# A change to a kernel

A Trainium2 kernel in raw Bass. Each change is traced through the code before it is run; then its result is given, and at the end why.

## The inputs

From the reference program:

~~~python
D_MODEL = 1024
BATCH = 1
SEQ = 256
DEPTH = 2
ATTN_WIDTH = D_MODEL // 2
HEAD_DIM = 64
N_ATTN_HEADS = ATTN_WIDTH // HEAD_DIM
DILATED_PATTERNS = ((128, 1), (512, 4), (2048, 16))
REL_BUCKETS = 32
REL_MAX_DISTANCE = 1024
SSM_WIDTH = D_MODEL - ATTN_WIDTH
SSM_GROUP = 16
SSM_GROUPS = SSM_WIDTH // SSM_GROUP
SSM_STATE = 64
STEP_MIN = 1e-3
STEP_MAX = 1e-1
PEER_HEADS = 8
PEER_KEYS = 128
PEER_EXPERTS = PEER_KEYS * PEER_KEYS
PEER_QUERY_DIM = 128
PEER_TOPK = 16
PEER_CHUNK = 128
EPS = 1e-6
NEG_INF = -1e30
kernel_name = "hybrid_dilated_attn_s5_peer_encoder"
_drawn_inputs = setup_inputs
def setup_inputs(seed: int = 0) -> dict:
    key = jax.random.key(seed)
    ks = jax.random.split(key, 24)
    f32 = jnp.float32
    def nrm(k, shape, scale):
        return jax.random.normal(k, shape, f32) * scale
    mix_in = 3 * ATTN_WIDTH + SSM_WIDTH
    ssm_shape = (DEPTH, 2, SSM_GROUPS, SSM_STATE)
    return {
        "x": nrm(ks[0], (BATCH, SEQ, D_MODEL), 1.0),
        "w_in": nrm(ks[1], (DEPTH, D_MODEL, mix_in), D_MODEL ** -0.5),
        "w_out": nrm(ks[2], (DEPTH, D_MODEL, D_MODEL), D_MODEL ** -0.5),
        "rel_bias": nrm(ks[3], (REL_BUCKETS, N_ATTN_HEADS), 0.5),
        "g_attn": 1.0 + nrm(ks[4], (DEPTH, ATTN_WIDTH), 0.05),
        "g_ssm": 1.0 + nrm(ks[5], (DEPTH, SSM_WIDTH), 0.05),
        "norm_mix": 1.0 + nrm(ks[6], (DEPTH, D_MODEL), 0.05),
        "norm_ffn": 1.0 + nrm(ks[7], (DEPTH, D_MODEL), 0.05),
        "lam_re": -0.5 + nrm(ks[8], ssm_shape, 0.01),
        "lam_im": math.pi * jnp.arange(SSM_STATE, dtype=f32) + nrm(ks[9], ssm_shape, 0.01),
        "log_step": jax.random.uniform(ks[10], (DEPTH, 2, SSM_GROUPS), f32,
                                       minval=math.log(STEP_MIN), maxval=math.log(STEP_MAX)),
        "b_re": nrm(ks[11], (DEPTH, 2, SSM_GROUPS, SSM_STATE, SSM_GROUP), (2 * SSM_GROUP) ** -0.5),
        "b_im": nrm(ks[12], (DEPTH, 2, SSM_GROUPS, SSM_STATE, SSM_GROUP), (2 * SSM_GROUP) ** -0.5),
        "c_re": nrm(ks[13], (DEPTH, 2, SSM_GROUPS, SSM_GROUP, SSM_STATE), (2 * SSM_STATE) ** -0.5),
        "c_im": nrm(ks[14], (DEPTH, 2, SSM_GROUPS, SSM_GROUP, SSM_STATE), (2 * SSM_STATE) ** -0.5),
        "d_skip": nrm(ks[15], (DEPTH, SSM_WIDTH), 1.0),
        "w_glu": nrm(ks[16], (DEPTH, SSM_WIDTH, 2 * SSM_WIDTH), SSM_WIDTH ** -0.5),
        "w_query": nrm(ks[17], (DEPTH, D_MODEL, PEER_HEADS * PEER_QUERY_DIM), D_MODEL ** -0.5),
        "sub_keys": nrm(ks[18], (DEPTH, 2, PEER_HEADS, PEER_KEYS, PEER_QUERY_DIM // 2),
                         (PEER_QUERY_DIM // 2) ** -0.5),
        "expert_u": nrm(ks[19], (DEPTH, PEER_EXPERTS, D_MODEL), D_MODEL ** -0.5),
        "expert_v": nrm(ks[20], (DEPTH, PEER_EXPERTS, D_MODEL), PEER_HEADS ** -0.5),
        "norm_final": 1.0 + nrm(ks[21], (D_MODEL,), 0.05),
    }
def setup_inputs(seed=0):
    import zlib
    import numpy as np
    out = dict(_drawn_inputs(seed))
    spreads = {}
    factors = {}
    for name, (base, spread) in spreads.items():
        noise = np.random.default_rng([zlib.crc32(name.encode()), seed]).standard_normal(out[name].shape)
        drawn = base * np.exp(spread * noise) if base else spread * noise
        out[name] = __import__('jax').numpy.asarray(drawn.astype(out[name].dtype))
    for name, factor in factors.items():
        out[name] = (out[name] * factor).astype(out[name].dtype)
    return out
~~~

## The kernel

This version passes the check below. Parts that the changes do not touch are left out, as marked.

~~~python
import concourse.bass as bass
from concourse import mybir
from contextlib import ExitStack
F32 = mybir.dt.float32
F32R = mybir.dt.float32r
U32 = mybir.dt.uint32
ALU = mybir.AluOpType
ACT = mybir.ActivationFunctionType
AX = mybir.AxisListType
P = 128
D = 1024
S = 256
DEPTH = 2
AW = 512
HD = 64
NH = 8
NQ = 4
# ... lines 18 to 23 stand in the diff
EPS = 1e-6
ROUND = 12582912.0
# ... lines 26 to 48 left out
def encoder(nc, x, w_in, w_out, w_glu, w_query, keys, expert_u, expert_v, rel_bias, gains,
            norm_final, ssm_par, ssm_b, ssm_c, consts, bucket_rows, out):
    ctx = ExitStack()
    with ctx:
        def sb(name, shape, dt=F32):
            return ctx.enter_context(nc.sbuf_tensor(name, shape, dt))
# ... lines 55 to 61 left out
        g_mix, g_ffn, g_cat, d_skip = gain[:, 0:8], gain[:, 8:16], gain[:, 16:24], gain[:, 24:28]
# ... lines 63 to 69 left out
        w_hl = [sb(f"w_hl{i}", [P, 2, S], F32R) for i in range(2)]
        u_raw = [sb(f"u_raw{i}", [P, DC, P]) for i in range(2)]
        v_raw_all = sb("v_raw", [P, 2 * D])
# ... lines 73 to 78 stand in the diff
                for rows in (w_hl[0][:, :, :], w_hl[1][:, :, :], act_w[:, :, :])]
        early_hl = [u_hl[0][:, :, :, :], u_hl[1][:, :, :, :]] + [
            v_hl[i][:, :, :].rearrange("p r (k n) -> p r k n", k=DC) for i in range(2)]
        iota_ps_cols = slice(S, S + PK)
        early_raw = [u_raw[i][:, :, :].rearrange("p k n -> p (k n)") for i in range(2)] + v_raw
        arena = sb("arena", [P, PK * S])
        gates = arena[:, :].rearrange("p (c t) -> p c t", t=S)
        at = [0]
        def take(words):
            at[0] += words
            assert at[0] <= PK * S
            return arena[:, at[0] - words:at[0]]
# ... lines 91 to 100 left out
        attn = take(TT * AW).rearrange("p (a n) -> p a n", a=TT)
        bias_f = take(NH * 3 * P)
        FIRST_READ = -(-at[0] // S)
        bias = bias_f.rearrange("p (h n) -> p h n", h=NH)
        big = at[0]
        tab = take(2 * NT * S).rearrange("p (s n t) -> p s n t", s=2, n=NT)
        turn_f = take(2 * 2 * S)
        turn = turn_f.rearrange("p (s r t) -> p s r t", s=2, r=2)
# ... lines 109 to 122 stand in the diff
        angle_t = probs_f.rearrange("p (n j) -> p n j", j=32)
        pT = take(2 * S).rearrange("p (s a t) -> p s a t", s=2, a=TT)
        yT = take(4 * S).rearrange("p (k t) -> p k t", k=4)
        ysum = take(2 * S).rearrange("p (s t) -> p s t", s=2)
        angle = take(NQ * NT * 32).rearrange("p (n j) -> p n j", j=32)
        par = take(3 * 32).rearrange("p (k n) -> p k n", k=3)
        sm = take(24 * 32).rearrange("p (k n) -> p k n", k=24)
        stat = take(32)
# ... lines 131 to 159 left out
        xb = xs
        gfin = arena[:, TT * D:TT * D + D]
# ... lines 162 to 167 stand in the diff
        s_const = sem("s_const")
        s_memset = sem("s_memset")
# ... lines 170 to 177 left out
        s_bias = sem("s_bias")
        s_layer = sem("s_layer")
# ... lines 180 to 185 left out
        s_p2 = sem("s_p2")
# ... lines 187 to 192 left out
        s_b_ld = [sem(f"s_b_ld{i}") for i in range(2)]
        s_c_ld = sem("s_c_ld")
        s_c_tmp = sem("s_c_tmp")
        s_proj = sem("s_proj")
        s_u_sb = sem("s_u_sb")
        s_qk_sb = sem("s_qk_sb")
        s_v_sb = sem("s_v_sb")
        s_turns = sem("s_turns")
        s_tab = sem("s_tab")
        s_c = sem("s_c")
        s_bu = sem("s_bu")
        s_pp = sem("s_pp")
        s_drive = sem("s_drive")
        s_state = sem("s_state")
        s_outs = sem("s_outs")
        s_outc = sem("s_outc")
        s_y = sem("s_y")
        s_ysum = sem("s_ysum")
        s_yT = sem("s_yT")
        s_score = sem("s_score")
        s_max = sem("s_max")
        s_exp = sem("s_exp")
        s_ptr = sem("s_ptr")
        s_pT = sem("s_pT")
        s_pv = sem("s_pv")
        s_attn = sem("s_attn")
# ... lines 219 to 248 left out
        s_u_ld = [sem(f"s_u_ld{i}") for i in range(2)]
        s_v_ld = [sem(f"s_v_ld{i}") for i in range(2)]
        s_vu_ld = [sem(f"s_vu_ld{i}") for i in range(2)]
        s_uv_ld = [sem(f"s_uv_ld{i}") for i in range(2)]
        s_u_hi = sem("s_u_hi")
        s_v_hi = sem("s_v_hi")
        s_u_lo = sem("s_u_lo")
        s_v_lo = sem("s_v_lo")
        s_u_mm = sem("s_u_mm")
        s_v_mm = sem("s_v_mm")
        s_gelu = sem("s_gelu")
# ... lines 260 to 265 left out
        def col(ap, i, n=1):
            return ap[:, bass.ds(i, n)]
        def over(ap, n):
            return ap.unsqueeze(1).broadcast_to([ap.shape[0], n, ap.shape[1]])
        @block.sync
        def _(sp):
# ... lines 272 to 278 left out
            def load_u(l, c, s):
                sp.dma_start(u_raw[s][:, :, :], expert_u[bass.ds(l * PK + c, 1), :, :]
                             .rearrange("o p n -> (o p) n").rearrange("p (k n) -> p k n", k=DC)).then_inc(s_u_ld[s], 16)
# ... lines 282 to 310 left out
            def layer(l, more):
# ... lines 312 to 314 left out
                with sp.Fori(0, NQ - 1) as q:
# ... lines 316 to 321 left out
                    sp.sem_inc(s_w_free, 1)
                    load_w(it + 1, 0, 2, s_w_qk)
                    sp.wait_ge(s_c_tmp, 1 + it + 1)
# ... lines 325 to 327 left out
                load_b(l * NQ + NQ - 1, 0)
                load_b(l * NQ + NQ - 1, 1)
# ... lines 330 to 344 stand in the diff
                    ih = l * PH + h
                    sp.dma_start(wq_slot[:, s, :, :], w_query[bass.ds(ih, 1), :, :]
                                 .rearrange("o p n -> (o p) n").rearrange("p (k n) -> p k n", k=DC))\
# ... lines 348 to 350 left out
                def next_u(c, s):
                    sp.wait_ge(s_u_lo, l * PK + c - 1)
# ... lines 353 to 402 left out
                with sp.Fori(0, (PK - EARLY - AHEAD - 10) // 2) as i:
                    for s in range(2):
                        next_v(i * 2 + s + EARLY + 10, s)
# ... lines 406 to 419 stand in the diff
            sp.wait_ge(s_layer, 1 + DEPTH)
            sp.dma_start(gfin, norm_final.partition_broadcast(P)).then_inc(s_gfin, 16)
# ... lines 422 to 425 left out
        def _(pe):
# ... lines 427 to 431 left out
            def transposes(src, a, sem_done):
# ... lines 433 to 437 left out
            with pe.Fori(0, DEPTH) as l:
# ... lines 439 to 442 left out
                def project(q, kind, lo, hi):
                    it = l * NQ + q
                    if lo == 0 and kind == 3:
                        pe.wait_ge(s_w_u, 16 * (it + 1))
                        pe.wait_ge(s_v_sb, 1 + it)
                    if lo == 0 and kind == 0:
                        pe.wait_ge(s_w_qk, 16 * (it + 1))
                        pe.wait_ge(s_qk_sb, 1 + it)
                    if lo == 0 and kind == 2:
                        pe.wait_ge(s_w_v, 16 * (it + 1))
                        pe.wait_ge(s_u_sb, it + 1)
                    if kind == 2:
                        for a in range(lo, hi):
                            for k in range(DC):
                                m = pe.matmul(ps[:, 1, a * P:(a + 1) * P], hT[:, k, a * P:(a + 1) * P],
                                              w_slot[:, 2, k, :], start=(k == 0), stop=(k == DC - 1))
                    else:
                        bank, o = {3: (1, S), 0: (0, 0), 1: (0, S)}[kind]
                        for k in range(lo, hi):
                            m = pe.matmul(ps[:, bank, o:o + S], w_slot[:, kind, k, :], hT[:, k, :],
# ... lines 463 to 500 stand in the diff
                                      kT[head * HD:(head + 1) * HD, :], start=False, stop=True)
                    m.then_inc(s_score, 1)
                def prob_transposes(q, head):
                    it = l * NQ + q
                    pe.wait_ge(s_exp, it * 2 + head + 1)
                    pe.wait_ge(s_pT, 1 + it * 2 + head)
# ... lines 507 to 513 stand in the diff
                    it = l * NQ + q
                    pe.wait_ge(s_v_sb, 1 + it + 1)
                    pe.wait_ge(s_pT, 1 + it * 2 + head + 1)
                    for a in range(TT):
                        s = 2 * head + a
                        for b in range(TT):
                            m = pe.matmul(ps[:, 2, s * HD:(s + 1) * HD], pT[:, a, b, :],
                                          v_sb[:, b, head * HD:(head + 1) * HD],
# ... lines 522 to 554 stand in the diff
                for a in range(TT):
                    for half in range(2):
# ... lines 557 to 582 left out
                def up(c, hl, bank, o):
                    n = l * PK + c
                    pe.wait_ge(s_u_lo, n + 1)
                    terms = ((0, 0), (0, 1), (1, 0))
# ... lines 587 to 681 left out
        def _(act):
            AHEAD_BANK = (6, 6, 7, 7, 4, 4, 5, 5)
            AHEAD_HALF = (0, 1, 0, 1, 0, 1, 0, 1)
            def fenced(func=ACT.Copy):
                act.activation(fence[0:1, 0:1], fence[0:1, 1:2], func)
# ... lines 687 to 696 left out
            with act.Fori(0, DEPTH) as l:
                table_of(ACT.Sqrt)
                act.wait_ge(s_layer, 1 + l)
                for a in range(TT):
# ... lines 701 to 703 left out
                    act.activation(stat[:, 2 + a:3 + a], stat[:, a:a + 1], ACT.Sqrt, bias=eps_c,
                                   scale=1.0 / D).then_inc(s_rms, 1)
                act.wait_ge(s_par, 16 * (l + 1))
                act.activation(sm[:, 0, :], par[:, 2, :], ACT.Exp).then_inc(s_p1, 1)
                act.wait_ge(s_p2, l + 1)
                act.activation(sm[:, 3, :], sm[:, 2, :], ACT.Exp)
                act.activation(sm[:, 9, :], sm[:, 7, :], ACT.Sin, scale=TWO_PI_BELOW)
                act.activation(sm[:, 8, :], sm[:, 7, :], ACT.Abs)
# ... lines 712 to 720 stand in the diff
                    act.activation(tab[:, 1, tiles, :], tab[:, 1, tiles, :], ACT.Sin, scale=-TWO_PI_BELOW,
                                   bias=half_pi_c).then_inc(s_tab, 1)
                def copy_u(q):
                    act.drain()
# ... lines 725 to 731 stand in the diff
                    act.activation(qT, ps[:, 0, 0:S], ACT.Copy, scale=HD ** -0.5)
                    act.activation(kT, ps[:, 0, S:2 * S], ACT.Copy).then_inc(s_qk_sb, 1)
                def copy_v(q):
                    act.wait_ge(s_proj, 3 + 3 * (l * NQ + q) + 3)
                    act.wait_ge(s_pv, 1 + l * NQ + q)
                    act.activation(v_sb, ps[:, 1, 0:S].rearrange("p (a n) -> p a n", a=TT), ACT.Copy)\
                        .then_inc(s_v_sb, 1)
# ... lines 739 to 784 stand in the diff
                for a in range(TT):
# ... lines 786 to 792 left out
                    act.activation(stat[:, 20 + 2 * a:22 + 2 * a], stat[:, 16 + 2 * a:18 + 2 * a], ACT.Sqrt,
                                   bias=eps_c, scale=1.0 / AW).then_inc(s_rms, 1)
                def high_u(c, s, nth):
                    act.wait_ge(s_u_ld[s], 16 * (l * U_LD + nth + 1))
                    act.wait_ge(s_u_mm, 2 + l * PK + c - 1)
                    act.activation(u_hl[s][:, 0, :, :], u_raw[s][:, :, :], ACT.Copy).then_inc(s_u_hi, 1)
# ... lines 799 to 894 left out
                def late(i, j, ups):
# ... lines 896 to 909 left out
            act.wait_ge(s_layer, 1 + DEPTH)
# ... lines 911 to 915 left out
            act.activation(stat[:, 2:4], stat[:, 0:2], ACT.Sqrt, bias=eps_c, scale=1.0 / D).then_inc(s_rms, 1)
        @block.vector
        def _(dve):
            dve.memset(rel_sb, 1.0).then_inc(s_relones, 1)
            dve.memset(fence[:, :], 0.0)
            dve.memset(eps_c, EPS)
# ... lines 922 to 933 stand in the diff
                return dve.tensor_tensor(o, a, b, op)
            with dve.Fori(0, DEPTH) as l:
# ... lines 936 to 941 left out
                def gained(dst, a, g, transposed, count, done):
                    for j in range(2):
                        dve.wait_ge(transposed, count + 2 * a + j + 1)
                        tt(dst[:, 4 * j:4 * j + 4, a * P:(a + 1) * P],
                           ps[:, 2 * a + j, :].rearrange("p (c t) -> p c t", c=4),
                           g[:, 4 * j:4 * j + 4].unsqueeze(2).broadcast_to([P, 4, P]), ALU.mult).then_inc(done, 1)
# ... lines 948 to 953 left out
                theta, sig, mag, turns, whole, phi = (sm[:, i, :] for i in (1, 2, 3, 4, 5, 7))
# ... lines 955 to 975 left out
                n_all = NQ * NT
# ... lines 977 to 983 left out
                tt(angle, angle, angle_t, ALU.subtract)
                dve.drain()
# ... lines 986 to 1000 stand in the diff
                    dve.drain()
                    tt(tab[:, 0, tiles, :], tab[:, 0, tiles, :], tab[:, 1, tiles, :], ALU.subtract)\
                        .then_inc(s_turns, 1)
                def two(j, n):
# ... lines 1005 to 1012 stand in the diff
                    tt(turn[:, s, :, :], src, two(1, n), ALU.mult)
                    tt(turn2[:, s, :, :], src, two(0, n), ALU.mult).then_inc(s_pp, 1)
# ... lines 1015 to 1065 stand in the diff
                f_re, f_im, nf_re, nf_im = (sm[:, i, :] for i in (17, 18, 19, 20))
                tt(re, mag, cos, ALU.mult)
                tt(im, mag, sin, ALU.mult)
# ... lines 1069 to 1087 left out
                dve.tensor_scalar(nf_re, f_re, -1.0, None, ALU.mult)
                dve.drain()
# ... lines 1090 to 1099 stand in the diff
                    dve.wait_ge(s_rms, 6 * l + 2 + a + 1)
                    r = 20 + 2 * a
                    dve.reciprocal(stat[:, r:r + 2], stat[:, r:r + 2])
# ... lines 1103 to 1106 left out
                def add_x(a, half):
                    dve.wait_ge(s_wo, 4 * l + 2 * a + half + 1)
# ... lines 1109 to 1266 left out
        def _(pool):
            def tt(o, a, b, op):
                return pool.tensor_tensor(o, a, b, op)
            def low_early(l, c, k):
                pool.wait_ge(s_u_hi, l * PK + c + 1)
                tt(early_hl[k][:, 1, :, :], early_raw[k].rearrange("p (k n) -> p k n", k=DC),
                   early_hl[k][:, 0, :, :].bitcast(F32), ALU.subtract).then_inc(s_u_lo, 1)
            def low_ahead(l, j):
                pool.wait_ge(s_u_hi, l * PK + EARLY + j + 1)
                tt(early_hl[j % 4][:, 1, :, :], u_raw[j % 2][:, :, :],
                   early_hl[j % 4][:, 0, :, :].bitcast(F32), ALU.subtract).then_inc(s_u_lo, 1)
            with pool.Fori(0, DEPTH) as l:
# ... lines 1279 to 1285 stand in the diff
                    pool.wait_ge(s_c_ld, 16 * (it + 1))
                    pool.wait_ge(s_c, 1 + it)
                    tt(fence[:, 3:4], fence[:, 4:5], fence[:, 4:5], ALU.add)
                    tt(c_tmp[:, 0, :, :], cre, f(17), ALU.mult)
                    tt(c_tmp[:, 1, :, :], cim, f(18), ALU.mult)
                    tt(c_tmp[:, 2, :, :], cre, f(20), ALU.mult)
                    tt(c_tmp[:, 3, :, :], cim, f(19), ALU.mult)
                    pool.drain()
                    tt(c_tmp[:, 0, :, :], c_tmp[:, 0, :, :], c_tmp[:, 1, :, :], ALU.subtract)
                    tt(c_tmp[:, 2, :, :], c_tmp[:, 2, :, :], c_tmp[:, 3, :, :], ALU.add).then_inc(s_c_tmp, 1)
                def drives(q, n):
                    s, it = n % 2, l * NQ + q
                    pool.wait_ge(s_pp, 2 + it * NT + n + 1)
                    pool.wait_ge(s_state, 2 * (it * NT + n) + 2)
                    tt(drive[:, s, 0, :], turn[:, s, 0, :], turn2[:, s, 1, :], ALU.add)
                    tt(drive[:, s, 1, :], turn[:, s, 1, :], turn2[:, s, 0, :], ALU.subtract).then_inc(s_drive, 1)
                def turn_out(q, n):
# ... lines 1303 to 1324 stand in the diff
                for j in range(4):
                    low_ahead(l, j)
                pool.wait_ge(s_selT, l + 1)
                low_after = {2: 4, 6: 5, 14: 6, 24: 7}
                for t in range(N_BATCH):
                    pool.wait_ge(s_hot1, l * N_BATCH + t + 1)
                    tt(hot1[t % BATCHES], hot1[t % BATCHES], sel_T[:, 2, t * HOT:(t + 1) * HOT].unsqueeze(2)
                       .broadcast_to([P, HOT, PK]), ALU.mult).then_inc(s_gated, 1)
                    if t in low_after:
                        low_ahead(l, low_after[t])
def kernel(x, w_in, w_out, rel_bias, g_attn, g_ssm, norm_mix, norm_ffn, lam_re, lam_im, log_step,
# ... lines 1336 to 1340 left out
    L = DEPTH
# ... lines 1342 to 1351 left out
    a_v = lay(expert_v, (L, PK, PK, D), (0, 1, 2, 3), (L * PK, PK, D))
    a_gain = np.ascontiguousarray(np.concatenate(
# ... lines 1354 to 1371 stand in the diff
    a_const[:, 0:P] = np.eye(P)
    a_const[:, P:2 * P] = np.eye(P)[::-1]
# ... lines 1374 to 1399 left out
~~~

## The check

Each version is built for the chip and then run in the instruction-level simulator with its race detector on. The run must end, and the outputs must be finite and agree with the reference within bounds. A version can fail by a data race, a semaphore race, a deadlock, NaN or inf, wrong values, a read of memory that it has not written, or a refusal by the build. The simulator fills memory that was never written with NaN and refuses most reads of bytes that still belong to an earlier tile.

## Change 1, to the kernel above

~~~diff
--- before.py
+++ after.py
@@ -18,6 +18,7 @@
 DC = D // P
 TT = S // P
 NT = 8
+PAIRS = NT // 2
 PH = 8
 PK = 128
 TOPK = 16
@@ -73,6 +74,7 @@
         v_raw = [v_raw_all[:, i * D:(i + 1) * D] for i in range(2)]
         u_all = v_raw_all[:, :].rearrange("p (q r t) -> p q r t", q=NQ, r=2)
         act_w = sb("act_w", [P, 2, S])
+        c_more = sb("c_more", [P, 3, NT, 32])
         hot1 = [v_raw[b // 2][:, b % 2 * HOT * PK:(b % 2 + 1) * HOT * PK].rearrange("p (j n) -> p j n", j=HOT)
                 for b in range(BATCHES)]
         hot2 = [rows.rearrange("p r t -> p (r t)").rearrange("p (j n) -> p j n", j=HOT)
@@ -109,14 +111,18 @@
         turn2 = take(2 * 2 * S).rearrange("p (s r t) -> p s r t", s=2, r=2)
         drive = take(2 * 2 * S).rearrange("p (s r t) -> p s r t", s=2, r=2)
         state = take(2 * 2 * S).rearrange("p (s r t) -> p s r t", s=2, r=2)
-        outc = take(2 * 2 * S).rearrange("p (s r t) -> p s r t", s=2, r=2)
-        outs = take(2 * 2 * S).rearrange("p (s r t) -> p s r t", s=2, r=2)
+        outc_a = take(2 * 2 * S).rearrange("p (s r t) -> p s r t", s=2, r=2)
+        outs_a = take(2 * 2 * S).rearrange("p (s r t) -> p s r t", s=2, r=2)
+        outc_b, outs_b = (u_raw[i][:, :, :].rearrange("p k n -> p (k n)").rearrange("p (s r t) -> p s r t", s=2, r=2)
+                          for i in range(2))
+        outc = [outc_a[:, 0, :, :], outc_a[:, 1, :, :], outc_b[:, 0, :, :], outc_b[:, 1, :, :]]
+        outs = [outs_a[:, 0, :, :], outs_a[:, 1, :, :], outs_b[:, 0, :, :], outs_b[:, 1, :, :]]
         w_out_sb = arena[:, big:big + DC * D].rearrange("p (k n) -> p k n", k=DC)
         xn = arena[:, big + DC * D:big + DC * D + TT * D].rearrange("p (a n) -> p a n", a=TT)
         b_f = take(NT * 2 * P)
         b_sb = b_f.rearrange("p (n r m) -> p n r m", n=NT, r=2)
         mixT = b_f.rearrange("p (k t) -> p k t", k=DC)
-        c_sb = take(3 * NT * 32).rearrange("p (j n m) -> p j n m", j=3, n=NT)
+        c_sb0 = take(3 * NT * 32).rearrange("p (j n m) -> p j n m", j=3, n=NT)
         probs_f = take(4 * S)
         probs = probs_f.rearrange("p (s t) -> p s t", s=4)
         c_tmp = take(4 * NT * 32).rearrange("p (j n m) -> p j n m", j=4, n=NT)
@@ -162,6 +168,9 @@
         rows_sb = sel_T[0:33, 0:2, :].rearrange("p k t -> p (k t)")
         rel_sb = sel_T[0:33, 2, 0:NH]
         toep_sb = act_w[0:NH, :, :].rearrange("p k t -> p (k t)")
+        c_sb = [c_sb0, c_more[:, :, :, :]]
+        SCORE_BANK = (2, 4)
+        MAG_BANK = 3
         ps = ctx.enter_context(nc.psum_tensor("ps", [P, 8, 512], F32))
         toep_d = nc.dram_tensor("toep_scratch", [NH, TOEP], F32, kind="Internal")
         x_d = nc.dram_tensor("x_scratch", [P, TT * D], F32, kind="Internal")
@@ -330,15 +339,15 @@
                 sp.wait_ge(s_proj, 3 + (l + 1) * 3 * NQ)
                 sp.dma_start(w_glu_sb, w_glu[bass.ds(l, 1), :, :].rearrange("o p n -> (o p) n")
                              .rearrange("p (k n) -> p k n", k=4)).then_inc(s_wglu, 16)
-                sp.wait_ge(s_y, 2 + (l + 1) * NT * NQ)
+                sp.wait_ge(s_y, 4 + (l + 1) * NT * NQ)
                 sp.dma_start(w_out_sb, w_out[bass.ds(l, 1), :, :].rearrange("o p n -> (o p) n")
                              .rearrange("p (k n) -> p k n", k=DC)).then_inc(s_wout, 16)
                 def first_u(k):
                     sp.dma_start(early_raw[k], expert_u[bass.ds(l * PK + k, 1), :, :]
-                                 .rearrange("o p n -> (o p) n")).then_inc(s_uv_ld[k - 2], 16)
+                                 .rearrange("o p n -> (o p) n")).then_inc(s_u_ld[k] if k < 2 else s_uv_ld[k - 2], 16)
                 sp.wait_ge(s_ysum, 1 + NQ * (l + 1))
-                first_u(2)
-                first_u(3)
+                for k in range(4):
+                    first_u(k)
                 sp.wait_ge(s_x1, TT * (l + 1))
                 sp.dma_start(x_d.ap(), xs_f).then_inc(s_spill, 16)
                 def load_head(h, s):
@@ -406,14 +415,8 @@
                         next_u(i * 2 + s + EARLY + AHEAD + 10, s)
                 for c in range(PK - AHEAD, PK):
                     next_v(c, c % 2)
-                if more:
-                    for s in range(2):
-                        sp.wait_ge(s_u_lo, (l + 1) * PK)
-                        load_u(l + 1, s, s)
             for part in range(4):
                 first_load(0, part)
-            for s in range(2):
-                load_u(0, s, s)
             with sp.Fori(0, DEPTH - 1) as l:
                 layer(l, True)
             layer(DEPTH - 1, False)
@@ -463,38 +466,41 @@
                                           start=(k == 0), stop=(k == DC - 1))
                     if hi == (TT if kind == 2 else DC) and kind != 0:
                         m.then_inc(s_proj, 1)
-                def b_product(q, n):
+                def b_pair(q, p):
+                    it, half = l * NQ + q, p // 2
+                    if p % 2 == 0:
+                        pe.wait_ge(s_b_ld[half], 16 * (it + 1))
+                    if p == 0:
+                        pe.wait_ge(s_u_sb, it + 1)
+                    pe.wait_ge(s_pp, it * NT + 2 * p + 2)
+                    for r in range(2):
+                        for n in (2 * p, 2 * p + 1):
+                            rows = slice(32 * (n % 4), 32 * (n % 4) + 32)
+                            m = pe.matmul(ps[:, 5 + n % 2, r * S:(r + 1) * S], b_sb[rows, n, r, :],
+                                          u_all[rows, q, n // 4, :], start=True, stop=True)
+                            if r:
+                                m.then_inc(s_bu, 1)
+                def c_pair(q, p):
                     it = l * NQ + q
-                    if n % 4 == 0:
-                        pe.wait_ge(s_b_ld[n // 4 % 2], 16 * (it + n // NT + 1))
-                    if n % NT == 0:
-                        pe.wait_ge(s_u_sb, it + n // NT + 1)
-                    pe.wait_ge(s_pp, it * NT + n + 1)
-                    for r in range(2):
-                        m = pe.matmul(ps[:, 5 + n % 2, r * S:(r + 1) * S], b_sb[:, n % NT, r, :],
-                                      u_all[:, bass.ds(q + n // NT, 1), n % 2, :].rearrange("p o t -> p (o t)"),
-                                      start=True, stop=True)
-                    m.then_inc(s_bu, 1)
-                def c_product(q, n):
-                    it = l * NQ + q
-                    if n % NT == 0:
-                        pe.wait_ge(s_ysum, 1 + it + n // NT)
-                        pe.wait_ge(s_c, 1 + it + n // NT + 1)
-                    pe.wait_ge(s_outc, 1 + it * NT + n + 1)
-                    pe.wait_ge(s_outs, it * NT + n + 1)
-                    k, o = n % NT // 2, (n % 2) * S
-                    terms = ((0, outc[:, n % 2, 0, :]), (1, outs[:, n % 2, 1, :]),
-                             (2, outs[:, n % 2, 0, :]), (2, outc[:, n % 2, 1, :]))
-                    for j, (kind, rhs) in enumerate(terms):
-                        m = pe.matmul(ps[32 * k:32 * k + 32, 7, o:o + S], c_sb[:, kind, n % NT, :], rhs,
-                                      start=(j == 0), stop=(j == 3))
-                    m.then_inc(s_y, 1)
+                    if p == 0:
+                        pe.wait_ge(s_ysum, 1 + it)
+                        pe.wait_ge(s_c, 1 + it + 1)
+                    pe.wait_ge(s_outc, 2 + it * NT + 2 * p + 2)
+                    pe.wait_ge(s_outs, 2 + it * NT + 2 * p + 2)
+                    for j, (kind, part) in enumerate(((0, 0), (1, 1), (2, 0), (2, 1))):
+                        for n in (2 * p, 2 * p + 1):
+                            k, o = n % 4, n // 4 * S
+                            src = (outc, outs, outs, outc)[j][n % 4]
+                            m = pe.matmul(ps[32 * k:32 * k + 32, 7, o:o + S], c_sb[q % 2][:, kind, n, :],
+                                          src[:, part, :], start=(j == 0), stop=(j == 3))
+                            if j == 3:
+                                m.then_inc(s_y, 1)
                 def scores(q, head):
                     it = l * NQ + q
                     pe.wait_ge(s_qk_sb, 1 + it + 1)
                     pe.wait_ge(s_attn, 1 + it)
                     for a in range(TT):
-                        dst = ps[:, 2 + head, a * S:(a + 1) * S]
+                        dst = ps[:, SCORE_BANK[head], a * S:(a + 1) * S]
                         pe.matmul(dst, antiident, bias[:, bass.ds(q * 2 + head, 1), P - a * P:P - a * P + S]
                                   .rearrange("p o n -> p (o n)"), start=True, stop=False)
                         m = pe.matmul(dst, qT[head * HD:(head + 1) * HD, a * P:(a + 1) * P],
@@ -507,7 +513,7 @@
                     for a in range(TT):
                         for b in range(TT):
                             o = a * S + b * P
-                            m = pe.transpose(ps[:, 4, o:o + P], probs[:, 2 * head + a, b * P:(b + 1) * P],
+                            m = pe.transpose(ps[:, SCORE_BANK[head], o:o + P], probs[:, 2 * head + a, b * P:(b + 1) * P],
                                              ident)
                     m.then_inc(s_ptr, 1)
                 def values(q, head):
@@ -522,33 +528,47 @@
                                           start=(b == 0), stop=(b == TT - 1))
                     if head:
                         m.then_inc(s_pv, 1)
-                def mix_block(q, more):
-                    for n in range(1, NT + 1 if more else NT):
-                        if n + 2 < NT or more:
-                            b_product(q, n + 2)
-                        if n in (1, 2):
-                            scores(q, n - 1)
-                        if more:
-                            for kind, lo, hi in {1: ((3, 0, 6),), 2: ((3, 6, 8), (0, 0, 2)), 3: ((0, 2, 6),),
-                                                 4: ((0, 6, 8), (1, 0, 2)), 5: ((1, 2, 5),),
-                                                 6: ((1, 5, 8),), 7: ((2, 0, 1),), 8: ((2, 1, 2),)}[n]:
-                                project(q + 1, kind, lo, hi)
-                        c_product(q, n)
-                        if n in (5, 6):
-                            values(q, n - 5)
-                        if n in (4, 5):
-                            prob_transposes(q, n - 4)
+                def attention(q, s, late):
+                    if (s, late) == (0, True):
+                        if q == 0:
+                            pe.wait_ge(s_bias, 16 * (l + 1))
+                        scores(q, 0)
+                    if (s, late) == (1, False):
+                        scores(q, 1)
+                    if (s, late) == (2, False):
+                        prob_transposes(q, 0)
+                    if (s, late) == (2, True):
+                        values(q, 0)
+                    if (s, late) == (3, False):
+                        prob_transposes(q, 1)
+                    if (s, late) == (3, True):
+                        values(q, 1)
+                def projections(q, s, late):
+                    for kind, lo, hi in {(0, False): ((3, 0, 4),), (0, True): ((3, 4, 8),), (1, False): ((0, 0, 3),),
+                                         (1, True): ((0, 3, 8),), (2, False): ((1, 0, 3),), (2, True): ((1, 3, 8),),
+                                         (3, False): ((2, 0, 1),), (3, True): ((2, 1, 2),)}[s, late]:
+                        project(q, kind, lo, hi)
                 pe.wait_ge(s_hT, (2 * l + 1) * 4)
-                for kind in (3, 0, 1, 2):
-                    project(0, kind, 0, TT if kind == 2 else DC)
-                b_product(0, 0)
-                b_product(0, 1)
-                b_product(0, 2)
-                c_product(0, 0)
-                with pe.Fori(0, NQ - 1) as q:
-                    pe.wait_ge(s_bias, 16 * (l + 1))
-                    mix_block(q, True)
-                mix_block(NQ - 1, False)
+                project(0, 3, 0, DC)
+                project(0, 0, 0, DC)
+                b_pair(0, 0)
+                project(0, 1, 0, DC)
+                project(0, 2, 0, TT)
+                b_pair(0, 1)
+                for g in range(NQ * PAIRS):
+                    q, s = divmod(g, PAIRS)
+                    if s:
+                        attention(q, s, False)
+                    if q + 1 < NQ:
+                        projections(q + 1, s, False)
+                    if g + 2 < NQ * PAIRS:
+                        b_pair((g + 2) // PAIRS, (g + 2) % PAIRS)
+                    if g:
+                        c_pair((g - 1) // PAIRS, (g - 1) % PAIRS)
+                    if q + 1 < NQ:
+                        projections(q + 1, s, True)
+                    attention(q, s, True)
+                c_pair(NQ - 1, PAIRS - 1)
                 pe.wait_ge(s_wglu, 16 * (l + 1))
                 pe.wait_ge(s_yT, 1 + NQ * (l + 1))
                 pe.wait_ge(s_attn, 1 + NQ * (l + 1))
@@ -712,9 +732,9 @@
                 act.drain()
                 act.activation(sm[:, 10, :], sm[:, 8, :], ACT.Sin, scale=-TWO_PI_BELOW, bias=half_pi_c)\
                     .then_inc(s_p3, 1)
-                def angles(q, half):
-                    tiles = slice(half * NT // 2, (half + 1) * NT // 2)
-                    act.wait_ge(s_turns, 2 * (l * NQ + q) + half + 1)
+                def angles(g):
+                    tiles = slice(g % PAIRS * 2, g % PAIRS * 2 + 2)
+                    act.wait_ge(s_turns, l * NQ * PAIRS + g + 1)
                     act.activation(tab[:, 1, tiles, :], tab[:, 0, tiles, :], ACT.Abs)
                     act.drain()
                     act.activation(tab[:, 0, tiles, :], tab[:, 0, tiles, :], ACT.Sin, scale=TWO_PI_BELOW)
@@ -725,7 +745,7 @@
                     act.wait_ge(s_proj, 3 + 3 * (l * NQ + q) + 1)
                     fenced()
                     for r, src in enumerate((ps[:, 1, S:2 * S], ps[:, 1, S:2 * S][:, ::-1])):
-                        m = act.activation(u_all[:, bass.ds(q, 1), r, :].rearrange("p o t -> p (o t)"), src, ACT.Copy)
+                        m = act.activation(u_all[:, q, r, :], src, ACT.Copy)
                     m.then_inc(s_u_sb, 1)
                 def copy_qk(q):
                     act.wait_ge(s_proj, 3 + 3 * (l * NQ + q) + 2)
@@ -739,46 +759,55 @@
                 def copy_c(q):
                     it = l * NQ + q
                     act.wait_ge(s_c_tmp, 1 + it + 1)
-                    act.wait_ge(s_y, 2 + it * NT)
-                    act.activation(c_sb[:, 0, :, :], c_tmp[:, 0, :, :], ACT.Copy)
-                    act.activation(c_sb[:, 1, :, :], c_tmp[:, 0, :, :], ACT.Copy, scale=-1.0)
-                    act.activation(c_sb[:, 2, :, :], c_tmp[:, 2, :, :], ACT.Copy).then_inc(s_c, 1)
-                def mix_block(q, more):
-                    it = l * NQ + q
-                    angles(q, 1)
+                    if q >= 2:
+                        act.wait_ge(s_y, 4 + (it - 1) * NT)
+                    act.activation(c_sb[q % 2][:, 0, :, :], c_tmp[:, 0, :, :], ACT.Copy)
+                    act.activation(c_sb[q % 2][:, 1, :, :], c_tmp[:, 0, :, :], ACT.Copy, scale=-1.0)
+                    act.activation(c_sb[q % 2][:, 2, :, :], c_tmp[:, 2, :, :], ACT.Copy).then_inc(s_c, 1)
+                def exps(q, head):
+                    act.wait_ge(s_max, (l * NQ + q) * 2 + head + 1)
+                    for a in range(TT):
+                        s = 2 * head + a
+                        m = act.activation(probs[:, s, :], ps[:, SCORE_BANK[head], a * S:(a + 1) * S], ACT.Exp,
+                                           bias=stat[:, 8 + s:9 + s], accum_out=stat[:, 12 + s:13 + s])
+                    m.then_inc(s_exp, 1)
+                def copy_probs(q, head):
+                    act.wait_ge(s_ptr, 1 + (l * NQ + q) * 2 + head + 1)
+                    act.activation(pT, ps[:, SCORE_BANK[head], :].rearrange("p (s a n) -> p s a n", s=2, a=TT), ACT.Copy)\
+                        .then_inc(s_pT, 1)
+                def gelu_y(q):
+                    act.drain()
+                    act.wait_ge(s_ysum, 1 + l * NQ + q + 1)
+                    fenced(ACT.Gelu)
+                    act.activation(yT[:, q, :], ysum[:, 1, :], ACT.Gelu).then_inc(s_yT, 1)
+                copy_u(0)
+                copy_qk(0)
+                angles(0)
+                angles(1)
+                copy_v(0)
+                angles(2)
+                copy_c(0)
+                for q in range(NQ):
+                    more = q + 1 < NQ
+                    angles(q * PAIRS + 3)
+                    if q:
+                        gelu_y(q - 1)
                     if more:
                         copy_u(q + 1)
-                    for head in range(2):
-                        act.wait_ge(s_max, it * 2 + head + 1)
-                        for a in range(TT):
-                            s = 2 * head + a
-                            m = act.activation(probs[:, s, :], ps[:, 2 + head, a * S:(a + 1) * S], ACT.Exp,
-                                               bias=stat[:, 8 + s:9 + s], accum_out=stat[:, 12 + s:13 + s])
-                        m.then_inc(s_exp, 1)
-                    for head in range(2):
-                        if head and more:
-                            angles(q + 1, 0)
-                        act.wait_ge(s_ptr, 1 + it * 2 + head + 1)
-                        act.activation(pT, ps[:, 4, :].rearrange("p (s a n) -> p s a n", s=2, a=TT), ACT.Copy)\
-                            .then_inc(s_pT, 1)
+                    exps(q, 0)
+                    exps(q, 1)
                     if more:
+                        angles(q * PAIRS + 4)
+                    copy_probs(q, 0)
+                    if more:
+                        angles(q * PAIRS + 5)
                         copy_qk(q + 1)
+                    copy_probs(q, 1)
+                    if more:
                         copy_c(q + 1)
-                    act.drain()
-                    act.wait_ge(s_ysum, 1 + it + 1)
-                    fenced(ACT.Gelu)
-                    act.activation(yT[:, bass.ds(q, 1), :].rearrange("p o n -> p (o n)"), ysum[:, 1, :],
-                                   ACT.Gelu).then_inc(s_yT, 1)
-                    if more:
+                        angles(q * PAIRS + 6)
                         copy_v(q + 1)
-                copy_u(0)
-                copy_qk(0)
-                angles(0, 0)
-                copy_c(0)
-                copy_v(0)
-                with act.Fori(0, NQ - 1) as q:
-                    mix_block(q, True)
-                mix_block(NQ - 1, False)
+                gelu_y(NQ - 1)
                 act.wait_ge(s_attn, 1 + NQ * (l + 1))
                 for a in range(TT):
                     squares(attn[:, a, :], AW, 16 + 2 * a, probs_f[:, a * AW:(a + 1) * AW])
@@ -922,12 +951,13 @@
             dve.memset(half_pi_c, HALF_PI).then_inc(s_memset, 1)
             dve.sem_inc(s_hot_free, 4)
             dve.sem_inc(s_gates, 4)
-            for counter in (s_u_mm, s_v_mm, s_gelu, s_pp, s_drive, s_y):
+            for counter in (s_u_mm, s_v_mm, s_gelu, s_pp, s_drive, s_outc, s_outs):
                 dve.sem_inc(counter, 2)
             dve.sem_inc(s_proj, 3)
             dve.sem_inc(s_state, 4)
+            dve.sem_inc(s_y, 4)
             dve.sem_inc(s_bu, NT)
-            for counter in (s_layer, s_c, s_c_tmp, s_qk_sb, s_v_sb, s_attn, s_pT, s_pv, s_outc, s_ysum, s_yT,
+            for counter in (s_layer, s_c, s_c_tmp, s_qk_sb, s_v_sb, s_attn, s_pT, s_pv, s_ysum, s_yT,
                             s_ptr, s_sc, s_sc_sb, s_sc_used):
                 dve.sem_inc(counter, 1)
             def tt(o, a, b, op):
@@ -986,15 +1016,18 @@
                 tt(angle_t, wide(12), ab, ALU.mult)
                 dve.drain()
                 tt(angle, angle, angle_t, ALU.add)
-                def block_turns(q, half, first=False):
-                    it = l * NQ + q
-                    tiles = slice(half * NT // 2, (half + 1) * NT // 2)
-                    some = angle[:, bass.ds(q * NT + half * NT // 2, NT // 2), :]
-                    shape = [P, NT // 2, 16, 16]
+                def block_turns(g):
+                    q, p = divmod(g, PAIRS)
+                    tiles = slice(2 * p, 2 * p + 2)
+                    some = angle[:, q * NT + 2 * p:q * NT + 2 * p + 2, :]
+                    shape = [P, 2, 16, 16]
                     a_part = some[:, :, 0:16].unsqueeze(3).broadcast_to(shape)
                     b_part = some[:, :, 16:32].unsqueeze(2).broadcast_to(shape)
                     dve.drain()
-                    dve.wait_ge(s_outc, 1 + it * NT - (0 if half or first else NT // 2))
+                    if q:
+                        done = 2 + l * NQ * NT + 2 * (g - PAIRS + 1)
+                        dve.wait_ge(s_outc, done)
+                        dve.wait_ge(s_outs, done)
                     tt(tab[:, 0, tiles, :].rearrange("p n (a b) -> p n a b", a=16), a_part, b_part, ALU.add)
                     dve.drain()
                     dve.tensor_scalar(tab[:, 1, tiles, :], tab[:, 0, tiles, :], ROUND, ROUND, ALU.add, ALU.subtract)
@@ -1005,8 +1038,8 @@
                     return over(tab[:, j, n % NT, :], 2)
                 def turn_in(q, n):
                     s, it = n % 2, l * NQ + q
-                    if n % 4 == 0:
-                        dve.wait_ge(s_tab, 2 * it + n // 4 + 1)
+                    if s == 0:
+                        dve.wait_ge(s_tab, it * PAIRS + n // 2 + 1)
                     dve.wait_ge(s_bu, NT + it * NT + n + 1)
                     dve.wait_ge(s_drive, it * NT + n + 1)
                     src = ps[:, 5 + s, :].rearrange("p (r t) -> p r t", r=2)
@@ -1015,51 +1048,39 @@
                 def scan(q, n):
                     s, it = n % 2, l * NQ + q
                     dve.wait_ge(s_drive, 2 + it * NT + n + 1)
-                    dve.wait_ge(s_y, it * NT + n + 1)
-                    r_all = col(mag, q * NT + n).broadcast_to([P, S])
+                    dve.wait_ge(s_outc, it * NT + n + 1)
+                    dve.wait_ge(s_outs, it * NT + n + 1)
+                    r_all = ps[:, MAG_BANK, q * NT + n:q * NT + n + 1].broadcast_to([P, S])
                     for r in range(2):
                         dve.tensor_tensor_scan(state[:, s, r, :], r_all, drive[:, s, r, :], 0.0,
                                                ALU.mult, ALU.add).then_inc(s_state, 1)
-                    dve.wait_ge(s_state, 4 + 2 * (it * NT + n + 1))
-                    tt(outs[:, s, :, :], state[:, s, :, :], two(0, n), ALU.mult).then_inc(s_outs, 1)
                 def row_max(q, head):
                     dve.wait_ge(s_score, (l * NQ + q) * 2 + head + 1)
                     dve.tensor_reduce(stat[:, 8 + 2 * head:10 + 2 * head],
-                                      ps[:, 2 + head, :].rearrange("p (a n) -> p a n", a=TT), AX.X, ALU.max,
+                                      ps[:, SCORE_BANK[head], :].rearrange("p (a n) -> p a n", a=TT), AX.X, ALU.max,
                                       negate=True).then_inc(s_max, 1)
                 def attn_out(q):
                     dve.wait_ge(s_pv, 1 + l * NQ + q + 1)
                     dve.reciprocal(stat[:, 24:28], stat[:, 12:16])
                     dve.drain()
                     for s in range(4):
-                        m = dve.tensor_scalar(attn[:, s % 2, bass.ds((q * 2 + s // 2) * HD, HD)],
+                        m = dve.tensor_scalar(attn[:, s % 2, (q * 2 + s // 2) * HD:(q * 2 + s // 2 + 1) * HD],
                                               ps[:, 2, s * HD:(s + 1) * HD], stat[:, 24 + s:25 + s], None,
                                               ALU.mult)
                     m.then_inc(s_attn, 1)
-                def mix_block(q, more):
+                def y_sum(q):
                     it = l * NQ + q
-                    for n in range(1, NT + 1 if more else NT):
-                        if n + 1 < NT or more:
-                            turn_in(q, n + 1)
-                        if n == 1:
-                            block_turns(q, 1)
-                        if n in (2, 3):
-                            row_max(q, n - 2)
-                        scan(q, n)
-                        if n == 4 and more:
-                            block_turns(q + 1, 0)
-                        if n == 7:
-                            attn_out(q)
-                    dve.wait_ge(s_y, 2 + (it + 1) * NT)
-                    dve.scalar_tensor_tensor(ysum[:, 0, :],
-                                             u_all[:, bass.ds(q, 1), 0, :].rearrange("p o t -> p (o t)"),
-                                             col(d_skip, q), ps[:, 7, 0:S], ALU.mult, ALU.add)
+                    dve.wait_ge(s_y, 4 + (it + 1) * NT)
+                    dve.scalar_tensor_tensor(ysum[:, 0, :], u_all[:, q, 0, :], d_skip[:, q:q + 1], ps[:, 7, 0:S],
+                                             ALU.mult, ALU.add)
                     dve.drain()
                     dve.wait_ge(s_yT, 1 + it)
                     tt(ysum[:, 1, :], ysum[:, 0, :], ps[:, 7, S:2 * S][:, ::-1], ALU.add).then_inc(s_ysum, 1)
                 dve.wait_ge(s_tr, 8 * l + 4)
                 dve.memset(fence[:, 2:3], 0.0)
-                block_turns(0, 0, first=True)
+                dve.tensor_copy(ps[:, MAG_BANK, 0:n_all], mag)
+                for g in range(3):
+                    block_turns(g)
                 dve.wait_ge(s_p3, l + 1)
                 sin, cos = sm[:, 9, :], sm[:, 10, :]
                 re, im, den, tmp = (sm[:, i, :] for i in (13, 14, 15, 16))
@@ -1090,10 +1111,25 @@
                 dve.tensor_scalar(nf_im, f_im, -1.0, None, ALU.mult).then_inc(s_coef, 1)
                 turn_in(0, 0)
                 turn_in(0, 1)
-                scan(0, 0)
-                with dve.Fori(0, NQ - 1) as q:
-                    mix_block(q, True)
-                mix_block(NQ - 1, False)
+                for g in range(NQ * PAIRS):
+                    q, s = divmod(g, PAIRS)
+                    if g + 1 < NQ * PAIRS:
+                        for j in range(2):
+                            turn_in((g + 1) // PAIRS, (g + 1) % PAIRS * 2 + j)
+                    if q and s == 0:
+                        attn_out(q - 1)
+                    scan(q, 2 * s)
+                    if s == 1:
+                        row_max(q, 0)
+                    scan(q, 2 * s + 1)
+                    if q and s == 0:
+                        y_sum(q - 1)
+                    if s == 1:
+                        row_max(q, 1)
+                    if g + 3 < NQ * PAIRS:
+                        block_turns(g + 3)
+                attn_out(NQ - 1)
+                y_sum(NQ - 1)
                 def gated_mix(a):
                     dve.wait_ge(s_sig, l * TT + a + 1)
                     tt(ssm[:, a, :], ps[:, 2 * a, :], ssm[:, a, :], ALU.mult).then_inc(s_ssm, 1)
@@ -1279,7 +1315,7 @@
                 def c_terms(q):
                     it = l * NQ + q
                     def f(i):
-                        return sm[:, i, bass.ds(q * NT, NT)].unsqueeze(2).broadcast_to([P, NT, 32])
+                        return sm[:, i, q * NT:(q + 1) * NT].unsqueeze(2).broadcast_to([P, NT, 32])
                     cre, cim = c_raw[:, :, 0, :], c_raw[:, :, 1, :]
                     pool.drain()
                     pool.wait_ge(s_coef, l + 1)
@@ -1303,22 +1339,19 @@
                     it = l * NQ + q
                     pool.wait_ge(s_state, 4 + 2 * (it * NT + n + 1))
                     pool.wait_ge(s_y, it * NT + n + 1)
-                    tt(outc[:, n % 2, :, :], state[:, n % 2, :, :], over(tab[:, 1, n % NT, :], 2), ALU.mult)\
-                        .then_inc(s_outc, 1)
-                def mix_block(q, more):
-                    for n in range(1, NT + 1 if more else NT):
-                        if n + 1 < NT or more:
-                            drives(q, n + 1)
-                        turn_out(q, n)
-                        if n == 5 and more:
-                            c_terms(q + 1)
-                c_terms(0)
+                    for dst, j, done in ((outc, 1, s_outc), (outs, 0, s_outs)):
+                        tt(dst[n % 4], state[:, n % 2, :, :], over(tab[:, j, n, :], 2), ALU.mult).then_inc(done, 1)
                 drives(0, 0)
                 drives(0, 1)
-                turn_out(0, 0)
-                with pool.Fori(0, NQ - 1) as q:
-                    mix_block(q, True)
-                mix_block(NQ - 1, False)
+                c_terms(0)
+                for g in range(NQ * PAIRS):
+                    q, s = divmod(g, PAIRS)
+                    for j in range(2):
+                        if g + 1 < NQ * PAIRS:
+                            drives((g + 1) // PAIRS, (g + 1) % PAIRS * 2 + j)
+                        turn_out(q, 2 * s + j)
+                    if s == 1 and q + 1 < NQ:
+                        c_terms(q + 1)
                 with pool.Fori(0, EARLY_LD) as i:
                     for k in range(4):
                         low_early(l, i * 4 + k, k)
@@ -1354,18 +1387,18 @@
         [columns(norm_mix, 8), columns(norm_ffn, 8), columns(g_attn, 4), columns(g_ssm, 4),
          columns(d_skip, 4)], axis=2))
     def per_state(a):
-        return np.asarray(a).reshape(L, 2, NQ, 4, 2, 64).transpose(0, 4, 5, 2, 3, 1).reshape(L, P, 32)
+        return np.asarray(a).reshape(L, 2, NQ, 4, 2, 64).transpose(0, 4, 5, 2, 1, 3).reshape(L, P, 32)
     steps = np.broadcast_to(np.asarray(log_step)[..., None], (L, 2, 32, 64))
     a_par = np.ascontiguousarray(np.stack([per_state(lam_re), per_state(lam_im), per_state(steps)], axis=2))
-    a_b = np.zeros((L, NQ, 4, 2, 16, 4, 2, 2, 2, 64), f32)
-    a_c = np.zeros((L, NQ, 2, 64, 4, 2, 2, 2, 16), f32)
+    a_b = np.zeros((L, NQ, 4, 2, 16, 2, 4, 2, 2, 64), f32)
+    a_c = np.zeros((L, NQ, 2, 64, 2, 4, 2, 2, 16), f32)
     for r, (b, c) in enumerate(((b_re, c_re), (b_im, c_im))):
         b = np.asarray(b).reshape(L, 2, NQ, 4, 2, 64, 16)
         c = np.asarray(c).reshape(L, 2, NQ, 4, 2, 16, 64)
         for k in range(4):
             for g in range(2):
-                a_b[:, :, k, g, :, k, :, r, g, :] = b[:, :, :, k, g].transpose(0, 2, 4, 1, 3)
-                a_c[:, :, g, :, k, :, r, g, :] = c[:, :, :, k, g].transpose(0, 2, 4, 1, 3)
+                a_b[:, :, k, g, :, :, k, r, g, :] = b[:, :, :, k, g].transpose(0, 2, 4, 1, 3)
+                a_c[:, :, g, :, :, k, r, g, :] = c[:, :, :, k, g].transpose(0, 2, 4, 1, 3)
     a_b = a_b.reshape(L * NQ, P, NT * 2 * P)
     a_c = a_c.reshape(L * NQ, P, NT * 2 * 32)
     a_const = np.zeros((P, NCONST), f32)
~~~

### Trace

1. Diff in order.
- `PAIRS = 4`.
- `c_more` adds 3·8·32·4 = 3072 bytes per partition.
- `outc`/`outs` become four slots each, two of them in `u_raw`.
- `c_sb` is doubled. `SCORE_BANK = (2, 4)`, `MAG_BANK = 3`.
- SP: the `s_y` base becomes 4, and `first_u` loads k = 0..3 in place of `load_u`.
- PE: `b_pair` on 32-row tiles (banks 5, 6), `c_pair` (bank 7), new schedule.
- ACT: `angles(g)`, double-buffered `copy_c`, `exps`, `copy_probs`, later `gelu_y`.
- DVE: `s_outc`/`s_outs` start at 2 and `s_y` at 4. `block_turns(g)` goes by pair, a copy of `mag` goes to PSUM, `scan` reads it there, and `outs` leaves DVE.
- Pool: `turn_out` makes both products, and `c_terms` runs at s = 1.
- Host: tile order becomes direction·4 + k.

2. Host layout. Is n = dir·4 + k used everywhere? `per_state` transposes to (L, g, 64, NQ, dir, k). `a_b[:, :, k, g, :, :, k, r, g, :]` leaves (L, NQ, 16, dir, 64), and the source transpose (0,2,4,1,3) gives the same. `a_c` leaves (L, NQ, 64, dir, 16), which also matches. In the kernel, `u_all[rows, q, n // 4, :]` takes direction n//4, and rows 32·(n%4) are block k. `c_pair` puts y at quadrant n%4, column half n//4, and `y_sum` reverses the second half. The values agree.

3. Row tiles in `b_pair`. Do two row tiles meet in one bank? In pair 0, n = 0 uses rows 0-31 and bank 5, while n = 1 uses rows 32-63 and bank 6. Pair 1 uses rows 64 and 96 on banks 5 and 6. It waits `s_pp >= 4`; with base 2, that means `turn_in` 0 and 1 have read pair 0. For pair 15, `s_pp >= 32` means all 30 earlier tiles were read. The two row tiles of a pair never share a bank.

4. `c_pair` flags. Tiles 2p and 2p+1 interleave, but in quadrants k and k+1. The Trainium skill's PSUM page says a first matmul clears bits per bank × quadrant, so neither clears the other. Tile 4 returns to quadrant 0 after tile 0's group has ended, and its data stays. Different column tiles in one bank are allowed.

5. Slot counts of outputs. `turn_out` n waits `s_y >= it*NT+n+1`, base 4: for n = 4 that is 5, so product 0 is done, and slot n%4 is free. For n = 31, 32 means product 27 is done. `scan` n waits `s_outc` and `s_outs >= n+1`, base 2: tile n−2's state has been read. `drives` waits `s_state >= 2n+2`, base 4: scan n−2 is done. `turn_in` waits `s_drive >= n+1`, base 2: drive n−2 is done. All four close.

6. Angle tables. `block_turns(4)` runs at the end of DVE trip g = 1 and waits for 2 + 2·1 = 4 on both counters, so pair 0's two products are done. `turn_in` of pair 0 is earlier on DVE, with the `dve.drain()` of `block_turns` between. Last: `block_turns(15)` waits 2 + 24 = 26, which is pair 11, also tiles 6 and 7. ACT waits `s_turns >= g+1`.

7. `c_sb`. `copy_c(2)` waits `s_y >= 4 + 8`, so q = 0's eight products are done and buffer 0 is free. `copy_c(3)` waits 20, which frees buffer 1. `c_tmp` is held by `s_c >= 1+it` on Pool.

8. Attention banks. `prob_transposes(q, 0)` overwrites bank 2 after `s_exp`, and `values(q, 0)` overwrites it after `s_pT`. `values(q, 1)` follows head 1's copy. `scores(q+1, 0)` waits `s_attn`, after DVE has read bank 2. Bank 4 is reused after the same wait, which follows `s_pv` and thus `s_pT`. `pT` is read by `values(q, 0)` before PE issues head 1's transposes, whose completion gates the next copy. `copy_qk(q+1)` waits for kind 1, issued after `scores(q, 1)`.

9. Deadlock trace. PE's prologue needs `turn_in(0,0)` and `turn_in(0,1)`, which need `angles(0)` and the early `b_pair(0,0)`. DVE g = 0 needs tile 3, from `b_pair(0,1)` and `angles(1)`. `exps(0,0)` needs `row_max` at DVE g = 1, which needs scores from PE g = 0. `angles(4)` needs DVE g = 1's end, not the probability copies. At g = 4, `y_sum(0)` needs `c_pair(0,3)` in PE trip 4. That trip first needs `copy_v(1)`, which needs `angles(6)` from DVE g = 3. `gelu_y(0)` then needs `y_sum(0)`, and `c_pair(1,0)` is PE g = 5. At the tail, `attn_out(3)` and `y_sum(3)` wait only on PE's last pairs. No cycle appears in printed lines. SP's hidden load waits cannot be traced.

10. `u_raw` reuse. `first_u(0)` and `first_u(1)` wait `s_ysum >= 1 + NQ*(l+1)`, after every `s_y`, so the product reads are over. Each increments `s_u_ld[k]` once, replacing the removed `load_u` increment. `w_out_sb` covers 8192 words: tab 4096, then turn, turn2, drive and state of 1024 each. Full `s_y` means all were read.

11. The moved read of `mag`. `dve.tensor_copy(ps[:, MAG_BANK, 0:n_all], mag)` stands after the `s_tr` wait and before `block_turns` 0..2; `dve.wait_ge(s_p3, l + 1)` comes only afterwards. `mag` is `sm[:, 3, :]`, written by ACT: `act.activation(sm[:, 3, :], sm[:, 2, :], ACT.Exp)`. That instruction has no increment; the next ACT increment is on `sm[:, 10, :]`, `s_p3`. Is another edge present? ACT's Exp itself waits `s_p2`, a DVE increment, which is the opposite direction. `s_rms` and `s_p1` are incremented before the Exp on ACT, so they say nothing about it.

12. Could `s_tr` carry the order? It counts PE transposes of the normalized rows. ACT's printed stream from the Exp to `s_p3` holds only the Exp, Sin, Abs, drain and Sin, then `angles`; none feeds a transpose. `block_turns(0..2)` with q = 0 waits on nothing, and it stands after the copy anyway. In the old code the first reads of `mag`, in `re` and in `scan`, followed `s_p3`. Lines 955-975 and 977-983 of DVE are left out, but the printed angle work uses `angle`, `angle_t` and `wide(12)`, not ACT's exponentials. On printed lines, write and read are unordered in both layers.

13. The bank 3 copy otherwise: DVE may write fp32 to PSUM, `gained` read that bank on DVE earlier, with DVE drains between, and PE's transposes into it are covered by `s_tr`. PE's later writes follow `s_yT`. `scan` has one PSUM input.

14. Weighing. Slots, banks, layout and trip order all hold. The one open fault is step 11: ACT's write of `sm[:, 3, :]` against DVE's copy. Timing may well give right values, since DVE does a long angle computation first, but a race detector goes by ordering. Only a wait in the left-out DVE lines could rescue it. The forecast is a data race on `mag`, met early in layer 0.

Verdict before the run: it fails with a data race (chance of passing: 27 in 100).

### Result

The version failed with a data race.

~~~text
RaceCondition: Single-core race (core 0)
READ(arena) without proper synchronization with prior op WRITE(arena) which is Activation instruction #9, but this READ is only synchronized with Activation instructions through #8.
Prior Instruction I-4121 : ACT Activation wait:S[s_p2]>=R[Activation_tmp_4105] out=[dt.float32@arena_set+29888:[[32768, 128], [1, 32]]] in=[dt.float32@arena_set+29856:[[32768, 128], [1, 32]], 0, 1, 0] func=ActivationFunctionType.Exp 
Current Instruction I-5858 : DVE TensorCopy out=[dt.float32@ps_set+1536:[[4096, 128], [1, 32]]] in=[dt.float32@arena_set+29888:[[32768, 128], [1, 32]]] 
~~~

## Trying a fix

Step 11 found this fault. I-4121, Activation #9, is the unincremented Exp into `mag` at arena offset 29888; I-5858 is the copy to `ps` offset 1536, bank 3. DVE is ordered only through #8. The copy must follow `s_p3`, which the old reads of `mag` followed.

~~~diff
--- before.py
+++ after.py
@@ -1079,8 +1079,8 @@
                 dve.wait_ge(s_tr, 8 * l + 4)
                 dve.memset(fence[:, 2:3], 0.0)
-                dve.tensor_copy(ps[:, MAG_BANK, 0:n_all], mag)
                 for g in range(3):
                     block_turns(g)
                 dve.wait_ge(s_p3, l + 1)
+                dve.tensor_copy(ps[:, MAG_BANK, 0:n_all], mag)
                 sin, cos = sm[:, 9, :], sm[:, 10, :]
                 re, im, den, tmp = (sm[:, i, :] for i in (13, 14, 15, 16))
~~~

The increment of `s_p3` sits on ACT's last Sin, behind a drain after the Exp, so the moved copy reads a finished `mag`. The first scan comes later, with the drain after `nf_re` between, so the copy has landed in bank 3. No count or space changes and no wait is added, so no new cycle. The main risk is a second fault in the new schedule, such as a left-out load wait around `u_raw`. Chance of passing: 77 in 100.

The patched version passed the check.

The run confirms that the copy behind `dve.wait_ge(s_p3, l + 1)` ends the race, and the forecast's second fault did not show; the patched version was not run on a chip. This cures the fault and keeps the change whole, giving up only the copy's chance to run before that wait. "must follow `s_p3`" is too strong: a waited-for increment on the Exp itself would also order it.

## Why change 1 failed

The rule, from the message, is that a read must be synchronized with the other engine's write. In the first kernel `dve.wait_ge(s_p3, l + 1)` stood before the printed reads of `mag`, and on ACT a drain separates the Exp from that increment.

A chip is exposed too: the Trainium skill's overview page calls unsynchronized access to one memory by two engines a real hazard. A stale `mag` would give that layer's scans wrong decay factors.

The trace in hindsight. The forecast was right. Step 11 decided it: it found that the Exp "has no increment" and that the earlier ACT increments come before it. Step 12 rested partly on left-out DVE lines, and step 14 left them as a possible rescue; the message settles that no such wait orders the copy. Step 9 could not trace those of SP's load waits that are not printed. The patched version keeps every other part of the change, so in its run the simulator found no race or deadlock in the slot counts, banks and trip order of steps 3 to 10. Step 12's "in both layers" fits the `Fori` body, though the message shows one occurrence.

Two details in the trace are false, though neither bears on the fault. Step 9 says that `attn_out(3)` and `y_sum(3)` "wait only on PE's last pairs". `attn_out` waits on `s_pv`, from `values`, and `y_sum` also has `dve.wait_ge(s_yT, 1 + it)`, which for q = 3 is ACT's `gelu_y(2)`. Step 12 puts `angles` directly after the `s_p3` Sin, but `copy_u(0)` and `copy_qk(0)` run before `angles(0)`.

To carry over. When a change adds a read of a value that another engine writes, or moves one up, find that write's own increment, or that of a later engine instruction on its queue, and check that a wait for it, direct or through a chain of waits, stands before the read.
